# A change to a kernel

A Trainium2 kernel in raw Bass. Each change is traced through the code before it is run; then its result is given, and at the end why.

## The inputs

From the reference program:

~~~python
D_MODEL = 1024
BATCH = 1
SEQ = 256
DEPTH = 1
MEM_LEN = 256
GLA_HEADS = 4
GLA_DK = 64
GLA_DV = 128
GLA_RANK = 16
GLA_TAU = 16.0
GLA_CHUNK = 64
GLA_QK = GLA_HEADS * GLA_DK
GLA_V = GLA_HEADS * GLA_DV
FOX_HEADS = 4
FOX_HD = 128
FOX_W = FOX_HEADS * FOX_HD
FOX_BLOCK = 128
MEM_HEADS = 4
MEM_HD = 128
MEM_W = MEM_HEADS * MEM_HD
N_BRANCH = 3
BRANCH_W = 512
D_FF = -(-8 * D_MODEL // (3 * 256)) * 256
EPS = 1e-6
IN_SIZES = (GLA_QK, GLA_QK, GLA_V, GLA_V, GLA_RANK,
            FOX_W, FOX_W, FOX_W, FOX_HEADS,
            MEM_W,
            N_BRANCH * D_MODEL)
IN_WIDTH = sum(IN_SIZES)
IN_OFFSETS = tuple(int(o) for o in np.cumsum(IN_SIZES)[:-1])
DEPTH_2 = 2
N_MIXERS = 2
NORM_EPS = 1e-6
NEG = -1e30
D_FF_2 = 4 * D_MODEL
RET_HEADS = 4
RET_DK = D_MODEL // RET_HEADS
RET_DV = 2 * RET_DK
RET_CHUNK = 128
RET_THETA = 10000.0
RET_IN = 2 * RET_HEADS * RET_DK + 2 * RET_HEADS * RET_DV
MOBA_HEADS = 8
MOBA_DH = D_MODEL // MOBA_HEADS
MOBA_BLOCK = 256
def setup_inputs(seed=0):
    out = dict(first_inputs(seed))
    for name, value in second_inputs(seed + 1).items():
        if name != "x":
            out[name + "_2"] = value
    return out
def setup_inputs(seed=0):
    import zlib
    import numpy as np
    out = dict(_drawn_inputs(seed))
    spreads = {}
    factors = {'g_gla_out': 35.448,
     'b_fox_f': 26.056,
     'g_fox_q': 104.588,
     'g_fox_k': 107.333,
     'g_mem': 8.0,
     'g_mem_q': 8.0,
     'g_mem_k': 8.0,
     'ln_mlp_post_1_2': 21.488,
     'b_gla_a': 3.072,
     'g_ffn': 8.0,
     'ln_mix_post_0_2': 42.184,
     'ln_mlp_pre_0_2': 37.408,
     'ln_mlp_post_0_2': 40.816,
     'ln_mix_pre_1_2': 3.489,
     'ln_mix_post_1_2': 44.016,
     'ln_mix_pre_0_2': 4.31,
     'ln_mlp_pre_1_2': 8.0}
    for name, (base, spread) in spreads.items():
        noise = np.random.default_rng([zlib.crc32(name.encode()), seed]).standard_normal(out[name].shape)
        drawn = base * np.exp(spread * noise) if base else spread * noise
        out[name] = __import__('jax').numpy.asarray(drawn.astype(out[name].dtype))
    for name, factor in factors.items():
        out[name] = (out[name] * factor).astype(out[name].dtype)
    return out
~~~

## The kernel

This version passes the check below. Parts that the changes do not touch are left out, as marked.

~~~python
from contextlib import ExitStack
import numpy as np
import concourse.bass as bass
from concourse import mybir
F32 = mybir.dt.float32
F32R = mybir.dt.float32r
U32 = mybir.dt.uint32
EXP_AND_LN = 6
ALU = mybir.AluOpType
ACT = mybir.ActivationFunctionType
AX = mybir.AxisListType
P = 128
TOK = 256
D = 1024
DK = D // P
C = 512
EPS = 1e-6
# ... lines 18 to 22 left out
HD = 128
RING = 4
# ... lines 25 to 28 left out
def plan():
    G, U, kts = {}, {}, []
    def unit(name, widths):
        U[name] = len(U)
        G[name] = len(kts)
        kts.extend(widths)
# ... lines 35 to 64 left out
G, U, KTS = plan()
NG = len(KTS)
UNITS = list(U)
GEND = {n: (G[UNITS[k + 1]] if k + 1 < len(UNITS) else NG) for k, n in enumerate(UNITS)}
def plan_drain():
    drain, count = {}, {"act": 0, "dve": 0}
    for n in UNITS:
        by = "dve" if n.startswith(("gate", "branch", "wout", "ffd", "reto", "down", "mobao")) else "act"
# ... lines 73 to 76 left out
TOGETHER = [("branch_gla1", "branch_fox1"), ("wout0", "wout1"), ("mobao0", "mobao1")]
def reads(name, t):
    for a, b in TOGETHER:
        if name in (a, b):
            return DRAIN[a][1] + 2 * t + (name == b) + 1
    return DRAIN[name][1] + t + 1
MOBA_COLS = [0, 1024, 512, 1536, 2048, 2560]
IN_COLS = {"gqk": 0, "gv": 512, "gg": 1024, "fq": 1552, "fk": 2064, "fv": 2576, "mq": 3092}
GATE_COL = {"gla": 3604, "fox": 3604 + D, "mem": 3604 + 2 * D}
BRANCH_ROW = {"gla": 0, "fox": 1, "mem": 2}
def plan_aux():
    plan, used = {}, [0] * 4
    def use(name, banks, first=0):
        for b, bank in enumerate(banks):
# ... lines 91 to 145 left out
    use("x5T", [0, 1, 2, 3])
    for n in range(8):
# ... lines 148 to 153 stand in the diff
    i = np.arange(P)[None, :]
    same = (s // 64) == (i // 64)
# ... lines 156 to 173 left out
def rotary_tables():
# ... lines 175 to 184 left out
    tiles = lambda a: a.reshape(2, P, -1).transpose(1, 0, 2)
# ... lines 186 to 218 left out
def build(nc, wstream, x_in, mem_in, cpack, gpack, wsmall, w_a2, b_a, b_fox, b_gate, post, rett, mobat, dmask, out):
    ctx = ExitStack()
    with ctx:
# ... lines 222 to 229 left out
        xTh = at("xTh", [P, DK, TOK], 104, F32R)
        xTl = at("xTl", [P, DK, TOK], 112, F32R)
# ... lines 232 to 242 left out
        MQ = at("MQ", [P, 2, C], R + 28)
        GQK = at("GQK", [P, 2, C], R + 32)
        FQ = at("FQ", [P, 2, C], R + 24)
        FK = at("FK", [P, 2, C], R + 28)
# ... lines 247 to 250 left out
        GV = at("GV", [P, 2, C], R + 44)
# ... lines 252 to 260 left out
        mqT = at("mqT", [P, 4, TOK], R + 52)
# ... lines 262 to 271 left out
        go = at("go", [P, 2, C], R + 72)
# ... lines 273 to 286 left out
        RG = at("RG", [P, 4, 2, C], R + 48)
# ... lines 288 to 291 left out
        rge = at("rge", [P, 2, C], 127)
# ... lines 293 to 299 left out
        BQ = at("BQ", [P, 2, 2, C], R)
        BK = at("BK", [P, 2, 2, C], R + 8)
# ... lines 302 to 304 left out
        bqT = at("bqT", [P, 8, TOK], R + 24)
        bkT = at("bkT", [P, 8, TOK], R + 32)
# ... lines 307 to 313 left out
        def K(name, a=0, b=None):
            o, w = CONST[name]
            return cst[:, o + a:o + (w if b is None else b)]
# ... lines 317 to 319 left out
        def S(name, a=0, b=None):
            o, w = SCAL[name]
            return sc[:, o + a:o + (w if b is None else b)]
        ident = K("ident")
        sems = {}
        def sem(name):
            if name not in sems:
                sems[name] = ctx.enter_context(nc.semaphore(name))
            return sems[name]
# ... lines 329 to 332 left out
        half_done = sem("half_done")
# ... lines 334 to 340 left out
        def wait_unit(eng, name, t):
            if t == 0:
                eng.wait_ge(half_done, U[name] + 1)
            else:
                eng.wait_ge(gran_used, GEND[name])
        def wait_drained(eng, name, t):
            eng.wait_ge(drained[DRAIN[name][0]], reads(name, t))
        def ss_count(p, n, t):
            return 2 * t + n + 1 if p == "p4" else 2 * n + t + 1
        def bank(name, t):
            return ps[2 * (U[name] % 2) + t][:, :]
        def wait_aux(eng, name, b=0):
            k, n = AUX[(name, b)]
            eng.wait_ge(aux_ready[k], n)
            return aux[k]
# ... lines 356 to 358 left out
        def free(ins, name, b=0):
            return ins.then_inc(aux_free[AUX[(name, b)][0]], 1)
# ... lines 361 to 383 left out
                    sp.dma_start(out_rows[:, t, n * C:(n + 1) * C], x[:, t, n * C:(n + 1) * C]).then_inc(sem("out_done"), 16)
            sp.wait_ge(sem("out_done"), 64)
# ... lines 386 to 404 stand in the diff
            pool.dma_start(wsm[:, :, :], wsmall).then_inc(sem("small_in"), 16)
            pool.dma_start(wa2[:, :], w_a2).then_inc(sem("small_in"), 16)
            pool.dma_start(brow[:, :], b_a).then_inc(sem("small_in"), 16)
            pool.dma_start(S("b_fox"), b_fox.broadcast_to([P, 4])).then_inc(sem("small_in"), 16)
            pool.wait_ge(sem("cst_in"), 16)
# ... lines 410 to 416 stand in the diff
            for e in range(3):
                nc.gpsimd.tensor_tensor(gla_e[:, 1 + e, :, :], gla_e[:, 1 + e, :, :],
                                        GQK[:, :, 0:256] if e == 0 else GQK[:, :, 256:512],
                                        ALU.mult).then_inc(sem("gla_in"), 1)
            pool.wait_ge(sem("gg_rec"), 1)
            wait_drained(pool, "gg", 1)
# ... lines 423 to 438 stand in the diff
                    if k >= 2:
                        wait_drained(pool, GATES[k - 2], 1)
                    c0 = BRANCH_ROW[b] * D + n * C
                    pool.dma_start(grow[:, (k % 2) * C:(k % 2 + 1) * C], b_gate[:, c0:c0 + C].broadcast_to([P, C]))\
                        .then_inc(sem(f"bias{k % 2}"), 16)
            power("x1", 2)
            def swiglu(n, count):
                pool.wait_ge(sem("lsig_ready"), count + 2)
                gup = gu[:, n % 2, :, 0:256]
                nc.gpsimd.tensor_tensor(gup, gup, gu[:, n % 2, :, 256:512], ALU.mult).then_inc(sem("ff_prod"), 1)
                pool.wait_ge(sem("ff_prod"), count + 1)
                pool.wait_ge(sem("ff_rec"), count + 1)
                nc.gpsimd.tensor_tensor(gup, gup, fe[:, n % 2, :, :], ALU.mult).then_inc(sem("ff_h"), 1)
# ... lines 452 to 459 left out
            for h in range(4):
                wait_drained(pool, f"ret{8 + h}", 1)
                pool.wait_ge(sem("rg_rec"), h + 1)
                nc.gpsimd.tensor_tensor(RG[:, h, :, :], RG[:, h, :, :], rge[:, :, :], ALU.mult).then_inc(sem("rg_silu"), 1)
# ... lines 464 to 466 left out
            pool.dma_start(grow[:, :], post[0:1, :].broadcast_to([P, D])).then_inc(sem("post_in"), 16)
            def after_mix(p, xk, nxt):
                for t in range(2):
                    pool.wait_ge(sem(f"{p}_var"), t + 1)
                    nc.gpsimd.tensor_tensor(S(f"{p}_rstd", t, t + 1), S(f"{p}_var", t, t + 1),
                                            K("minus_half"), ALU.pow).then_inc(sem(f"{p}_rstd"), 1)
                if nxt is not None:
                    pool.wait_ge(drained["dve"], nxt[1])
                    pool.dma_start(grow[:, :], post[nxt[0]:nxt[0] + 1, :].broadcast_to([P, D])).then_inc(sem("post_in"), 16)
                    power(xk, 2)
            def squares(m):
                def one(n, count):
                    pool.wait_ge(drained["act"], 2 * count + (DRAIN[f"up{m}_0"][1] + 2))
                    h = hrow[:, n % 2, :, :]
                    nc.gpsimd.tensor_tensor(h, h, h, ALU.mult).then_inc(sem(f"h{m}_rows"), 1)
# ... lines 482 to 492 left out
            def rope(k, unit, rows, key):
# ... lines 494 to 497 left out
                for m, (half, f) in enumerate(((0, cos), (1, sin), (1, cos), (0, sin))):
                    nc.gpsimd.tensor_tensor(btmp[:, m, :, :, :], halves[half], f, ALU.mult).then_inc(sem("rope_part"), 1)
                pool.wait_ge(sem("rope_part"), 4 * k + 4)
                nc.gpsimd.tensor_tensor(halves[0], btmp[:, 0, :, :, :], btmp[:, 1, :, :, :], ALU.subtract).then_inc(sem("rope_half"), 1)
                nc.gpsimd.tensor_tensor(halves[1], btmp[:, 2, :, :, :], btmp[:, 3, :, :, :], ALU.add).then_inc(sem(key), 1)
                pool.wait_ge(sem("rope_half"), k + 1)
                pool.wait_ge(sem(key), k // 2 + 1)
# ... lines 505 to 511 left out
        def _(pe):
# ... lines 513 to 521 left out
            def granule(slot, lo_value, th, tl, kts, pair, first, last, read_out):
                pe.wait_ge(lo_ready, lo_value)
                for t in range(2):
                    if first:
                        read_out(t)
                    mm = half_granule(slot, th, tl, kts, pair, t, first, last)
                    if t == 0 and last:
                        mm.then_inc(half_done, 1)
                mm.then_inc(gran_used, 1)
            def bank_read(name):
                def wait(t):
                    if U[name] >= 2:
                        wait_drained(pe, UNITS[U[name] - 2], t)
                return wait
            def kts_of(name, g):
                k0 = sum(KTS[G[name]:g])
                return range(k0, k0 + KTS[g])
            def product(name, operand, before=None, leave=0):
                th, tl = operand
                for g in range(G[name], GEND[name] - leave):
                    if before and g - G[name] in before:
                        before[g - G[name]]()
                    granule(g % RING, g + 1, th, tl, kts_of(name, g), U[name] % 2, g == G[name], g == GEND[name] - 1,
                            bank_read(name))
            def tile_by_tile(steps, before, steps0=None, ready=None):
# ... lines 547 to 576 left out
            def turn_rows(name, rows, b):
                turn(name, b, [(kk * TOK + t * P, rows[:, t, (2 * b + kk) * P:(2 * b + kk + 1) * P])
                               for kk in range(2) for t in range(2)])
# ... lines 580 to 603 left out
            product("mk", (memTh, memTl), before={0: lambda: wait_operand("memT", (0, 1)), 1: turn_x})
# ... lines 605 to 637 left out
            for name, mat in (("cum", "chunk_upto"), ("suf", "chunk_after")):
                o = open_aux(name)
                for t in range(2):
                    mm = nc.tensor.matmul(o[:, t * 256:(t + 1) * 256], K(mat), gla_e[:, 0, t, :], start=True, stop=True)
                done(mm, name)
            o = open_aux("dec")
            for pr in range(2):
                for t in range(2):
# ... lines 646 to 655 stand in the diff
            product("gg", (xTh, xTl))
            wait_read(pe, "gqT")
# ... lines 658 to 668 left out
            wait_drained(pe, "gv", 1)
# ... lines 670 to 705 left out
            def turn_probs(name, h, pr, key, causal=False):
                pe.wait_ge(sem(key), 2 * h + 2)
# ... lines 708 to 716 left out
            wait_operand("mqT", range(2))
# ... lines 718 to 804 left out
            with pe.Fori(1, 5) as i:
                for n in (1, 2):
                    ff_unit(n, i)
# ... lines 808 to 814 stand in the diff
                return go_on
            product("ffd0", (ffTh, ffTl), before={q: ff_ready(q) for q in range(6)})
            product("ffd1", (ffTh, ffTl), leave=RING)
            tile_by_tile(steps_of(["ffd1"], (ffTh, ffTl)), {(1, 1): next_tile("x2T", x, added("ffd1"), 0)})
            begin(["ret0", "ret1"], "x2T", x, added("ffd1"))
            product("ret2", (xTh, xTl))
            def turn_rot(name, rows, key, j):
                pe.wait_ge(sem(key), j + 1)
# ... lines 823 to 857 left out
            product("ret8", (xTh, xTl))
            ret_out(2)
            ret_out(3)
            product("ret9", (xTh, xTl))
            product("ret10", (xTh, xTl))
            def turn_ret(h):
                pe.wait_ge(sem("ry_rows"), 2 * h + 2)
# ... lines 865 to 872 stand in the diff
                    if 1 <= h < 3:
                        turn_ret(h + 1)
                    wait_operand(f"ryT{h}", range(2))
                return go_on
            product("reto0", (ryTh, ryTl), before={h: ret_half0(h) for h in range(4)})
            tile_by_tile(steps_of(["reto1"], (ryTh, ryTl)), {(1, 2): next_tile("x3T", x, rows_ready("x3"), 0)})
            def mlp(m, xname, after):
                begin([f"up{m}_0", f"up{m}_1"], f"{xname}T", x, rows_ready(xname))
# ... lines 881 to 906 left out
                def before(q):
# ... lines 908 to 918 left out
            product("moba2", (xTh, xTl))
            def turn_moba(name, rows, key, j):
                pe.wait_ge(sem(key), j + 1)
                for b in range(2):
                    turn_rows(f"{name}{j}", rows[:, j, :, :], b)
            turn_moba("bqT", BQ, "bq_rot", 0)
            turn_moba("bkT", BK, "bk_rot", 0)
            product("moba3", (xTh, xTl))
            wait_operand("bqT0", range(2))
# ... lines 928 to 937 stand in the diff
                wait_operand("bqT1", range(2))
                wait_operand("bkT1", range(2))
                for h in range(4):
                    scores("bsc", h, bqT, bkT, 4)
            product("moba5", (xTh, xTl), before={1: second_scores})
# ... lines 943 to 945 left out
            wait_drained(pe, "moba4", 1)
# ... lines 947 to 959 left out
        def _(act):
# ... lines 961 to 971 left out
            def split(g, i=None):
                if g >= NG:
                    return
                slot, nk = g % RING, KTS[g]
                land, used = 16 * (g // RING + 1), g + 1 - RING
                act.wait_ge(landed[slot], land if i is None else i * 16 + land)
                if g >= RING:
                    act.wait_ge(gran_used, used if i is None else i * RING + used)
                nc.scalar.activation(Wh[:, slot, 0:nk, :], raw[:, slot, 0:nk, :], ACT.Copy).then_inc(hi_ready, 1)
            def unit(name, read_out=None, *urgent):
                for g in range(G[name], GEND[name] - 1):
                    split(g + RING)
                if read_out:
                    read_out()
                for step in urgent:
                    step()
# ... lines 988 to 994 stand in the diff
                                             scale=S(f"{key}_rstd", t, t + 1)).then_inc(drained["act"], 1)
                return go
            def high(name, b, dst, kts, gain=None):
                o = wait_aux(act, name, b)
                if gain is None:
                    nc.scalar.activation(dst[:, kts[0]:kts[-1] + 1, :], o[:, 0:TOK * len(kts)], ACT.Copy)\
                        .then_inc(sem(f"{name}_hi"), 1)
                    return
                for j, kt in enumerate(kts):
                    nc.scalar.activation(dst[:, kt, :], o[:, j * TOK:(j + 1) * TOK], ACT.Copy,
                                         scale=gcol(gain, kt)).then_inc(sem(f"{name}_hi"), 1)
            def high_tile(name, t, dst, gain=None):
                for b in (2 * t, 2 * t + 1):
                    o = wait_aux(act, name, b)
                    k0 = 4 * (b - 2 * t)
                    if gain is None:
                        nc.scalar.activation(dst[:, k0:k0 + 4, t * P:(t + 1) * P], o[:, :].rearrange("p (k t) -> p k t", t=P),
                                             ACT.Copy).then_inc(sem(f"{name}_hi"), 1)
                        continue
                    for j in range(4):
                        nc.scalar.activation(dst[:, k0 + j, t * P:(t + 1) * P], o[:, j * P:(j + 1) * P], ACT.Copy,
                                             scale=gcol(gain, k0 + j)).then_inc(sem(f"{name}_hi"), 1)
# ... lines 1017 to 1028 left out
            def square(scratch, src, total, signal, count, scale=1.0):
                if squared:
                    act.wait_ge(*squared.pop())
                nc.scalar.activation(scratch, src, ACT.Square, scale=scale, accum_out=total).then_inc(signal, 1)
                squared.append((signal, count))
            def square_sums(key, rows_of, scratch):
                for t in range(2):
                    square(scratch, rows_of[:, t, :], S(f"{key}_ss", t, t + 1), sem(f"{key}_ss"), t + 1)
# ... lines 1037 to 1049 left out
            nc.scalar.activation(wsmh[:, :, :], wsm[:, :, :], ACT.Copy).then_inc(sem("wsm_hi"), 1)
# ... lines 1051 to 1067 left out
            link(nc.scalar.activation(gla_e[:, 2, :, :], gla_e[:, 1, :, :], ACT.Exp, scale=-1.0))
            nc.scalar.activation(gla_e[:, 3, :, :], gla_e[:, 2, :, :], ACT.Ln, bias=1.0).then_inc(sem("gla_l"), 1)
            unit("gqk", rows("gqk", lambda t: GQK[:, t, :], "x0"))
            tau = 1.0 / 16.0
            o = wait_aux(act, "cum")
            nc.scalar.activation(gla_e[:, 1, :, :], o[:, :], ACT.Exp, scale=tau)
            free(nc.scalar.activation(gla_e[:, 2, :, :], o[:, :], ACT.Exp, scale=-tau), "cum")
            o = wait_aux(act, "suf")
# ... lines 1076 to 1090 stand in the diff
                    nc.scalar.activation(GG[:, t, :], bank("gg", t), ACT.Copy,
                                         scale=S("x0_rstd", t, t + 1)).then_inc(drained["act"], 1)
                wait_drained(act, "gg", 1)
# ... lines 1094 to 1096 left out
            unit("fq", rows("fq", lambda t: FQ[:, t, :], "x0"))
# ... lines 1098 to 1124 left out
            def gate_log(b, n, tiles=(0, 1)):
                def go():
# ... lines 1127 to 1140 left out
            def fq_turned():
                act.wait_ge(sem("q_gains"), 2)
# ... lines 1143 to 1180 left out
            def ff(n, i=None):
# ... lines 1182 to 1186 left out
                for t in range(2):
                    if t == 0:
                        act.wait_ge(half_done, count + (U["ffn0"] + 1))
                    else:
                        act.wait_ge(gran_used, GEND[name] if i is None else i * RING + GEND[name])
                    o = bank(name, t)
                    nc.scalar.activation(fe[:, n % 2, t, :], o[:, 0:256], ACT.Abs,
                                         scale=S("x1_rstd", t, t + 1)).then_inc(sem("ff_abs"), 1)
                    nc.scalar.activation(gu[:, n % 2, t, :], o[:, :], ACT.Copy,
                                         scale=S("x1_rstd", t, t + 1)).then_inc(drained["act"], 1)
                act.wait_ge(sem("ff_abs"), count * 2 + 2)
                nc.scalar.activation(fe[:, n % 2, :, :], fe[:, n % 2, :, :], ACT.Exp, scale=-1.0).then_inc(sem("ff_exp"), 1)
                act.wait_ge(sem("ff_exp"), count + 1)
                nc.scalar.activation(fe[:, n % 2, :, :], fe[:, n % 2, :, :], ACT.Ln, bias=1.0).then_inc(sem("log_ready"), 1)
                split(GEND[name] - 1 + RING, i)
                act.wait_ge(sem("lsig_ready"), count + 2)
                nc.scalar.activation(fe[:, n % 2, :, :], fe[:, n % 2, :, :], ACT.Exp).then_inc(sem("ff_rec"), 1)
            def ff_high(n, i=None):
                k, use = AUX[(f"ffT{n}", 0)]
                act.wait_ge(aux_ready[k], use if i is None else i + use)
# ... lines 1207 to 1213 stand in the diff
            ff(2)
            ff_high(1)
            with act.Fori(1, 5) as i:
# ... lines 1217 to 1226 stand in the diff
            wait_drained(act, "ffd1", 1)
            square_sums("x2", x, junk2[:, :])
            for j in range(2):
                unit(f"ret{j}", rows(f"ret{j}", lambda t: RQ[:, t, j * C:(j + 1) * C], "x2"))
            unit("ret2", rows("ret2", lambda t: RK[:, t, 0:C], "x2"))
            def rq_turned(j):
                for b in range(2):
                    o = wait_aux(act, f"rqT{j}", b)
                    nc.scalar.activation(rqT[:, 4 * j + 2 * b:4 * j + 2 * b + 2, :], o[:, :], ACT.Copy)\
# ... lines 1236 to 1241 left out
            def gate_rows(h):
                def go():
                    act.wait_ge(sem("rk_rot"), 2)
                    if h:
                        act.wait_ge(sem("rg_silu"), h)
                    for t in range(2):
                        wait_unit(act, f"ret{8 + h}", t)
                        o = bank(f"ret{8 + h}", t)
                        nc.scalar.activation(rge[:, t, :], o[:, :], ACT.Abs, scale=S("x2_rstd", t, t + 1))
                        nc.scalar.activation(RG[:, h, t, :], o[:, :], ACT.Copy,
                                             scale=S("x2_rstd", t, t + 1)).then_inc(drained["act"], 1)
                    if h < 3:
                        gate_log_rows(h)
                return go
            def gate_log_rows(h):
                wait_drained(act, f"ret{8 + h}", 1)
                log_part(rge[:, :, :])
            def ret_rows(h):
                for t in range(2):
                    o = wait_aux(act, f"ro{h}", t)
# ... lines 1262 to 1268 stand in the diff
            ret_rows(1)
            unit("ret8", gate_rows(0))
            sigmoid(rge[:, :, :], 13, sem("rg_rec"))
            ret_rows(2)
            ret_rows(3)
            unit("ret9", gate_rows(1))
            sigmoid(rge[:, :, :], 14, sem("rg_rec"))
            unit("ret10", gate_rows(2))
            sigmoid(rge[:, :, :], 15, sem("rg_rec"))
            def ry_high(h):
                for b in range(2):
                    k, use = AUX[(f"ryT{h}", b)]
# ... lines 1281 to 1288 stand in the diff
                    ry_high(h + 1)
                if h < 3:
                    split(G["reto0"] + h + RING)
            def down_squares(p, name, n, tiles=(0, 1)):
                for t in tiles:
                    wait_unit(act, name, t)
                    square(junk[:, 0:C], bank(name, t), S(f"{p}_ss", 2 * t + n, 2 * t + n + 1), sem(f"{p}_ss"), ss_count(p, n, t),
                           scale=D ** -0.5)
            down_squares("p2", "reto0", 0)
            split(G["reto0"] + 3 + RING)
            cross(GEND["reto1"], "x3T", "mpre0", lambda t: down_squares("p2", "reto1", 1, (t,)))
            def mlp(m, xname, p, after, gain):
                act.wait_ge(sem(f"{xname}_rows"), 4)
                square_sums(xname, x, junk[:, :])
                def up(n, i=None):
# ... lines 1304 to 1306 left out
                    for t in range(2):
                        if t == 0:
                            act.wait_ge(half_done, count + (U[f"up{m}_0"] + 1))
                        else:
                            act.wait_ge(gran_used, GEND[name] if i is None else i * RING + GEND[name])
                        nc.scalar.activation(hrow[:, n % 2, t, :], bank(name, t), ACT.Relu,
                                             scale=S(f"{xname}_rstd", t, t + 1)).then_inc(drained["act"], 1)
                    split(GEND[name] - 1 + RING, i)
                def h_high(n, i=None):
                    dst = hTh[:, :, :].rearrange("p (n b k) t -> p n b k t", b=2, k=2)
                    for b in range(2):
                        k, use = AUX[(f"h{m}T{n % 2}", b)]
                        use += (n - n % 2) // 2
# ... lines 1320 to 1326 stand in the diff
                with act.Fori(1, 4) as i:
                    up(0, i)
# ... lines 1329 to 1333 left out
                for g in range(G[f"down{m}_0"] + 1, GEND[f"down{m}_0"] - 1):
# ... lines 1335 to 1349 left out
            def bq_turned(j):
                for b in range(2):
                    o = wait_aux(act, f"bqT{j}", b)
                    free(nc.scalar.activation(bqT[:, 4 * j + 2 * b:4 * j + 2 * b + 2, :], o[:, :], ACT.Copy,
                                              scale=float(HD) ** -0.5), f"bqT{j}", b)
# ... lines 1355 to 1393 left out
        def _(dve):
# ... lines 1395 to 1399 left out
            def split(g, i=None):
                if g >= NG:
                    return
                slot, nk = g % RING, KTS[g]
                dve.wait_ge(hi_ready, g + 1 if i is None else i * RING + (g + 1))
                nc.vector.tensor_tensor(Wl[:, slot, 0:nk, :], raw[:, slot, 0:nk, :], Wh[:, slot, 0:nk, :].bitcast(F32),
                                        ALU.subtract).then_inc(lo_ready, 1)
            def unit(name, read_out=None, *urgent):
                for g in range(G[name], GEND[name] - 1):
                    split(g + RING)
                if read_out:
                    read_out()
                for step in urgent:
                    step()
                split(GEND[name] - 1 + RING)
# ... lines 1415 to 1446 left out
            def cross(g, name, gain, rows):
                rows(0)
                split(g)
                low_tile(name, 0, xTl, xTh, gain)
# ... lines 1451 to 1454 left out
                low_tile(name, 1, xTl, xTh, gain)
            def per_kt(o, n):
                return o[:, 0:n * TOK].rearrange("p (k t) -> p k t", t=TOK)
# ... lines 1458 to 1469 stand in the diff
                    .then_inc(sem("lsig_ready"), 1)
            def x_stats(k):
                power_in(k, 2, D, 2)
            def turned(name, b, dst, scale=None):
                o = wait_aux(dve, name, b)
                if scale is None:
                    free(nc.vector.tensor_copy(dst, o[:, :]), name, b)
                else:
                    free(nc.vector.tensor_scalar(dst, o[:, :], scale, None, ALU.mult), name, b)
# ... lines 1479 to 1487 left out
            power_in("mem", 2, D, 2)
# ... lines 1489 to 1491 left out
            nc.vector.tensor_scalar(S("gmq_s"), gcol("g_mq"), float(HD) ** -0.5, None, ALU.mult).then_inc(sem("q_gains"), 1)
            nc.vector.tensor_scalar(S("gfq_s"), gcol("g_fq"), float(HD) ** -0.5, None, ALU.mult).then_inc(sem("q_gains"), 1)
            x_stats("x0")
            unit("mk")
            head_sums("mk")
# ... lines 1497 to 1503 stand in the diff
                for t in range(2):
                    i = nc.vector.scalar_tensor_tensor(out=S("ffz", 4 * t, 4 * t + 4), in0=o[:, 32 * t + 16:32 * t + 20],
                                                       scalar=S("x0_rstd", t, t + 1), in1=S("b_fox"), op0=ALU.mult, op1=ALU.add)
                    if t == 1:
                        free(i, "small")
# ... lines 1509 to 1512 left out
                nc.vector.tensor_scalar(S("nlf"), S("lf"), -1.0, None, ALU.mult).then_inc(sem("nlf"), 1)
# ... lines 1514 to 1560 left out
            def normed(k, h, pr, rec, total, widths):
                link(nc.vector.reciprocal(rec(0, 2), total(0, 2)))
                for t in range(2):
                    v = pr[:, h % 4, t, 0:widths[t]]
                    nc.vector.tensor_scalar(v, v, rec(t, t + 1), None, ALU.mult).then_inc(sem(f"{k}_prob"), 1)
# ... lines 1566 to 1570 left out
            def gate_rows(b, n):
                def go():
                    k = 3 * n + BRANCHES.index(b)
                    dve.wait_ge(sem(f"bias{k % 2}"), 16 * (k // 2 + 1))
                    for t in range(2):
                        wait_unit(dve, f"gate_{b}{n}", t)
                        nc.vector.scalar_tensor_tensor(out=gate[b][:, t, :], in0=bank(f"gate_{b}{n}", t),
                                                       scalar=S("x0_rstd", t, t + 1), in1=grow[:, (k % 2) * C:(k % 2 + 1) * C],
                                                       op0=ALU.mult, op1=ALU.add).then_inc(sem("gate_z"), 1)
                    for t in (0, 1) if (b, n) != ("mem", 0) else (0,):
                        gate_lsig(b, n, t)
                return go
# ... lines 1583 to 1587 left out
            def branch_rows(b, n):
                def go(tiles=(0, 1)):
                    dve.wait_ge(sem("gate_rec"), 3 * n + BRANCHES.index(b) + 1)
                    for t in tiles:
# ... lines 1592 to 1596 left out
                        if b != "mem":
# ... lines 1598 to 1600 left out
                            nc.vector.tensor_tensor(m, m, gate[b][:, t, :], ALU.add).then_inc(sem("merged"), 1)
# ... lines 1602 to 1658 left out
            def add_rows(name, n):
                def go(tiles=(0, 1)):
                    for t in tiles:
                        wait_unit(dve, name, t)
                        v = x[:, t, n * C:(n + 1) * C]
                        nc.vector.tensor_tensor(v, bank(name, t), v, ALU.add).then_inc(drained["dve"], 1)
# ... lines 1665 to 1675 left out
            def ff_low(n, i=None):
                k, use = AUX[(f"ffT{n}", 0)]
                count = n if i is None else i * 2 + n
                dve.wait_ge(sem("ffT_hi"), count + 1)
                lo = ffTl[:, :, :].rearrange("p (n k) t -> p n k t", k=2)
                hi = f32(ffTh).rearrange("p (n k) t -> p n k t", k=2)
                nc.vector.tensor_tensor(lo[:, count, :, :], per_kt(aux[k], 2), hi[:, count, :, :], ALU.subtract)\
                    .then_inc(aux_free[k], 1)
            ff(0)
            ff(1)
            ff_low(0)
            ff(2)
            ff_low(1)
            with dve.Fori(1, 5) as i:
# ... lines 1690 to 1699 stand in the diff
                split(g + RING)
            cross(GEND["ffd1"], "x2T", "pre0", lambda t: add_rows("ffd1", 1)((t,)))
            x_stats("x2")
            dve.wait_ge(sem("rtab_in"), 16)
            def rotate(rows, j, key):
                def go():
                    wait_drained(dve, f"ret{j + (2 if key == 'rk_rot' else 0)}", 1)
# ... lines 1707 to 1715 left out
                    nc.vector.tensor_tensor(xs, xs, ts, ALU.add).then_inc(sem(key), 1)
                    dve.wait_ge(sem(key), j + 1)
# ... lines 1718 to 1735 left out
            def ry_rows(h):
                dve.wait_ge(sem("rg_silu"), h + 1)
                for t in range(2):
                    nc.vector.scalar_tensor_tensor(out=RO[:, t, h, :], in0=RO[:, t, h, :],
                                                   scalar=S("ro_rstd", 2 * h + t, 2 * h + t + 1), in1=RG[:, h, t, :],
                                                   op0=ALU.mult, op1=ALU.mult).then_inc(sem("ry_rows"), 1)
            def ry_low(h):
                for b in range(2):
                    k, _ = AUX[(f"ryT{h}", b)]
                    dve.wait_ge(sem("ryT_hi"), 2 * h + b + 1)
                    kt = 4 * h + 2 * b
                    nc.vector.tensor_tensor(ryTl[:, kt:kt + 2, :], per_kt(aux[k], 2), f32(ryTh)[:, kt:kt + 2, :],
                                            ALU.subtract).then_inc(aux_free[k], 1)
            unit("ret8", lambda: log_sigmoid(rge[:, :, :], RG[:, 0, :, :], 13))
# ... lines 1750 to 1764 stand in the diff
                    ry_low(h + 2)
                split(G["reto0"] + h + RING)
            def gained(p, name, n, k):
                def go(tiles=(0, 1)):
                    dve.wait_ge(sem("post_in"), 16 * k)
                    for t in tiles:
                        dve.wait_ge(sem(f"{p}_ss"), ss_count(p, n, t))
                        nc.vector.tensor_tensor(ygs(p)[:, t, n * C:(n + 1) * C], bank(name, t), grow[:, n * C:(n + 1) * C],
                                                ALU.mult).then_inc(drained["dve"], 1)
# ... lines 1774 to 1785 stand in the diff
                    for n in range(2):
                        v = x[:, t, n * C:(n + 1) * C]
                        nc.vector.scalar_tensor_tensor(out=v, in0=ygs(p)[:, t, n * C:(n + 1) * C], scalar=S(f"{p}_rstd", t, t + 1),
                                                       in1=v, op0=ALU.mult, op1=ALU.add).then_inc(sem(f"{xname}_rows"), 1)
            gained("p2", "reto0", 0, 1)()
# ... lines 1791 to 1796 stand in the diff
            cross(GEND["reto1"], "x3T", "mpre0", normed_rows("p2", "reto1", 1, "x3"))
            def mlp(m, xname, p, after, gain, post_k):
                x_stats(xname)
                def up(n, i=None):
                    name = f"up{m}_{n}"
                    split(G[name] + RING, i)
                    split(GEND[name] - 1 + RING, i)
# ... lines 1804 to 1839 left out
            def bk_turned(j):
                for b in range(2):
                    turned(f"bkT{j}", b, bkT[:, 4 * j + 2 * b:4 * j + 2 * b + 2, :])
            def masked_max(h):
# ... lines 1844 to 1852 left out
                nc.vector.tensor_scalar(b, nm, NEG, None, ALU.add).then_inc(sem("b_max"), 1)
            def moba_probs(h):
# ... lines 1855 to 1857 left out
                link(nc.vector.scalar_tensor_tensor(out=S("bs_l", *ks), in0=S("bs_b", *ks), scalar=float(TOK), in1=S("bs_sum", *ks),
                                                    op0=ALU.mult, op1=ALU.add))
                link(nc.vector.reciprocal(S("bs_rec", *ks), S("bs_l", *ks)))
                for t in range(2):
                    v = pr[:, h % 4, t, :]
                    nc.vector.tensor_scalar(v, v, S("bs_b", 2 * h + t, 2 * h + t + 1), S("bs_rec", 2 * h + t, 2 * h + t + 1),
                                            ALU.add, ALU.mult).then_inc(sem("b_prob"), 1)
            bk_turned(0)
            unit("moba3")
            for h in range(4):
# ... lines 1868 to 1877 stand in the diff
                for h in range(4, 8):
                    masked_max(h)
# ... lines 1880 to 1896 left out
    I = {k: np.asarray(v) for k, v in inputs.items()}
# ... lines 1898 to 1946 left out
~~~

## The check

Each version is built for the chip and then run in the instruction-level simulator with its race detector on. The run must end, and the outputs must be finite and agree with the reference within bounds. A version can fail by a data race, a semaphore race, a deadlock, NaN or inf, wrong values, a read of memory that it has not written, or a refusal by the build. The simulator fills memory that was never written with NaN and refuses most reads of bytes that still belong to an earlier tile. The race detector takes semaphore waits and drains, with what follows from them, as order. Queue order serves between TensorE's matmuls and transposes, except in the row-tile case below; on another engine it does not order a compute instruction's write after an earlier compute instruction's read, whatever the distance. It also counts as data races, when nothing orders them, two engines on one PSUM bank and 32-partition quadrant, reads included; two matmuls from different row tiles of one tiling mode into one bank and quadrant; and two Pool instructions in which different Q7 cores both read or both write the same 16 partitions, the cores being counted from each operand's start partition. A wait on an engine's compute instruction covers its earlier compute instructions. Most reads of SBUF or PSUM bytes last written under another tensor's name are refused, padding included.

## Change 1, to the kernel above

~~~diff
--- before.py
+++ after.py
@@ -148,6 +148,8 @@
         use(f"h1T{n}", [2 * n % 4, 2 * n % 4 + 1])
     return plan
 AUX = plan_aux()
+NORMS = {key: n + 1 for n, key in enumerate(
+    ("mem", "x0", "mk", "mq", "go", "fq", "fk", "x1", "x2", "ro", "x3", "x4", "x5"))}
 CONST = {}
 def pack_constants():
     s = np.arange(P)[:, None]
@@ -386,19 +388,19 @@
         @block.gpsimd
         def _(pool):
             def power(key, n):
-                pool.wait_ge(sem(f"{key}_var"), 1)
+                pool.wait_ge(sem("norm_var"), NORMS[key])
                 nc.gpsimd.tensor_tensor(S(f"{key}_rstd", 0, n), S(f"{key}_var", 0, n),
-                                        K("minus_half").broadcast_to([P, n]), ALU.pow).then_inc(sem(f"{key}_rstd"), 1)
+                                        K("minus_half").broadcast_to([P, n]), ALU.pow).then_inc(sem("norm_rstd"), 1)
             def per_head(rows):
                 return rows[:, :, :].rearrange("p t (h d) -> p (t h) d", d=HD)
             def times_head(rows, key):
-                pool.wait_ge(sem(f"{key}_rstd"), 1)
+                pool.wait_ge(sem("norm_rstd"), NORMS[key])
                 v = per_head(rows)
                 return nc.gpsimd.tensor_tensor(v, v, S(f"{key}_rstd").unsqueeze(2).broadcast_to([P, 8, HD]), ALU.mult)
             def head_norm(key, unit, rows, before):
                 wait_drained(pool, unit, 1)
                 if before:
-                    pool.wait_ge(sem(before), 1)
+                    pool.wait_ge(sem("norm_var"), NORMS[before])
                 nc.gpsimd.tensor_tensor(sq[:, :, :], rows[:, :, :], rows[:, :, :], ALU.mult).then_inc(sem(f"{key}_sq"), 1)
                 power(key, 8)
                 times_head(rows, key).then_inc(sem(f"{key}_unit"), 1)
@@ -410,7 +412,7 @@
             power("mem", 2)
             power("x0", 2)
             head_norm("mk", "mk", MK, None)
-            head_norm("mq", "mq", MQ, "mk_var")
+            head_norm("mq", "mq", MQ, "mk")
             wait_drained(pool, "gqk", 1)
             wait_read(pool, "cum")
             wait_read(pool, "suf")
@@ -423,16 +425,16 @@
             nc.gpsimd.tensor_tensor(GG[:, :, :], GG[:, :, :], gexp[:, :, :], ALU.mult).then_inc(sem("gg_silu"), 1)
             for t in range(2):
                 wait_read(pool, "o", t)
-            pool.wait_ge(sem("mq_var"), 1)
+            pool.wait_ge(sem("norm_var"), NORMS["mq"])
             nc.gpsimd.tensor_tensor(sq[:, :, :], go[:, :, :], go[:, :, :], ALU.mult).then_inc(sem("go_sq"), 1)
             power("go", 8)
             pool.wait_ge(sem("gg_silu"), 1)
             nc.gpsimd.tensor_tensor(GG[:, :, :], go[:, :, :], GG[:, :, :], ALU.mult).then_inc(sem("go_gated"), 1)
             pool.wait_ge(sem("go_gated"), 1)
             times_head(GG, "go").then_inc(sem("go_unit"), 1)
-            head_norm("fq", "fq", FQ, "go_var")
-            head_norm("fk", "fk", FK, "fq_var")
-            pool.wait_ge(sem("fk_var"), 1)
+            head_norm("fq", "fq", FQ, "go")
+            head_norm("fk", "fk", FK, "fq")
+            pool.wait_ge(sem("norm_var"), NORMS["fk"])
             for n in range(2):
                 for q, b in enumerate(BRANCHES):
                     k = 3 * n + q
@@ -646,10 +648,11 @@
                     mm = nc.tensor.matmul(o[:, 4 * pr + 2 * t:4 * pr + 2 * t + 2], gla_e[:, 0, t, pr * P:(pr + 1) * P],
                                           K("half"), start=True, stop=True)
             done(mm, "dec")
-            pe.wait_ge(sem("mq_unit"), 1)
-            for b in range(2):
-                turn_rows("mqT", MQ, b)
-            product("gv", (xTh, xTl))
+            def turn_mq():
+                pe.wait_ge(sem("mq_unit"), 1)
+                for b in range(2):
+                    turn_rows("mqT", MQ, b)
+            product("gv", (xTh, xTl), before={1: turn_mq})
             for name, e in (("gqT", 1), ("gkT", 2)):
                 pe.wait_ge(sem("gla_in"), e)
                 turn_rows(name, gla_e[:, e, :, :], 0)
@@ -808,7 +811,7 @@
                     ff_turned(n - 1, i)
             def ff_ready(q):
                 def go_on():
-                    if q == 1:
+                    if q == 3:
                         ff_turned(10)
                     for n in range(2 * q, min(2 * q + 2, FFN // 256)):
                         wait_operand(f"ffT{n}", (0,))
@@ -865,8 +868,7 @@
                 for b in range(2):
                     turn(f"ryT{h}", b, [(kk * TOK + t * P, RO[:, t, h, (2 * b + kk) * P:(2 * b + kk + 1) * P])
                                         for kk in range(2) for t in range(2)])
-            turn_ret(0)
-            product("ret11", (xTh, xTl))
+            product("ret11", (xTh, xTl), before={1: lambda: turn_ret(0)})
             turn_ret(1)
             def ret_half0(h):
                 def go_on():
@@ -928,10 +930,8 @@
             wait_operand("bkT0", range(2))
             for h in range(4):
                 scores("bsc", h, bqT, bkT)
-            def turn_second():
-                turn_moba("bqT", BQ, "bq_rot", 1)
-                turn_moba("bkT", BK, "bk_rot", 1)
-            product("moba4", (xTh, xTl), before={1: turn_second})
+            product("moba4", (xTh, xTl), before={1: lambda: turn_moba("bqT", BQ, "bq_rot", 1)})
+            turn_moba("bkT", BK, "bk_rot", 1)
             for h in range(4):
                 turn_probs("bpT", h, bprob, "b_prob")
             def second_scores():
@@ -988,7 +988,7 @@
                 split(GEND[name] - 1 + RING)
             def rows(name, dst, key):
                 def go():
-                    act.wait_ge(sem(f"{key}_rstd"), 1)
+                    act.wait_ge(sem("norm_rstd"), NORMS[key])
                     for t in range(2):
                         wait_unit(act, name, t)
                         nc.scalar.activation(dst(t), bank(name, t), ACT.Copy,
@@ -1076,15 +1076,16 @@
             free(nc.scalar.activation(gla_e[:, 3, :, :], o[:, :], ACT.Exp, scale=tau), "suf")
             o = wait_aux(act, "dec")
             free(nc.scalar.activation(S("dec"), o[:, 0:8], ACT.Exp, scale=tau), "dec")
-            act.wait_ge(sem("q_gains"), 1)
-            for b in range(2):
-                o = wait_aux(act, "mqT", b)
-                free(nc.scalar.activation(mqT[:, 2 * b:2 * b + 2, :], o[:, :], ACT.Copy, scale=S("gmq_s")), "mqT", b)
-            unit("gv", rows("gv", lambda t: GV[:, t, :], "x0"))
+            def mq_turned():
+                act.wait_ge(sem("q_gains"), 1)
+                for b in range(2):
+                    o = wait_aux(act, "mqT", b)
+                    free(nc.scalar.activation(mqT[:, 2 * b:2 * b + 2, :], o[:, :], ACT.Copy, scale=S("gmq_s")), "mqT", b)
+            unit("gv", mq_turned, rows("gv", lambda t: GV[:, t, :], "x0"))
             o = wait_aux(act, "gqT")
             free(nc.scalar.activation(gqT[:, :, :], o[:, :], ACT.Copy, scale=64.0 ** -0.5), "gqT")
             def gg_rows():
-                act.wait_ge(sem("x0_rstd"), 1)
+                act.wait_ge(sem("norm_rstd"), NORMS["x0"])
                 for t in range(2):
                     wait_unit(act, "gg", t)
                     nc.scalar.activation(gexp[:, t, :], bank("gg", t), ACT.Abs, scale=S("x0_rstd", t, t + 1))
@@ -1207,7 +1208,7 @@
                 dst = ffTh[:, :, :].rearrange("p (n k) t -> p n k t", k=2)
                 nc.scalar.activation(dst[:, n if i is None else i * 2 + n, :, :], aux[k][:, :], ACT.Copy)\
                     .then_inc(sem("ffT_hi"), 1)
-            act.wait_ge(sem("x1_rstd"), 1)
+            act.wait_ge(sem("norm_rstd"), NORMS["x1"])
             ff(0)
             ff(1)
             ff_high(0)
@@ -1217,10 +1218,10 @@
                 for n in (1, 2):
                     ff(n, i)
                     ff_high(n - 1, i)
-            split(G["ffd0"] + RING)
-            ff_high(10)
-            for g in range(G["ffd0"] + 1, GEND["ffd0"]):
+            for g in range(G["ffd0"], GEND["ffd0"]):
                 split(g + RING)
+                if g == G["ffd0"] + 2:
+                    ff_high(10)
             for g in range(G["ffd1"], GEND["ffd1"] - RING):
                 split(g + RING)
             cross(GEND["ffd1"], "x2T", "pre0")
@@ -1262,7 +1263,7 @@
                     nc.scalar.activation(RO[:, t, h, :], o[:, :], ACT.Copy)
                     k, n = AUX[(f"ro{h}", t)]
                     square(junk[:, 0:C], o[:, :], S("ro_ss", 2 * h + t, 2 * h + t + 1), aux_free[k], n)
-            act.wait_ge(sem("x2_rstd"), 1)
+            act.wait_ge(sem("norm_rstd"), NORMS["x2"])
             for h in range(4):
                 wait_read(act, "rsc", h)
             ret_rows(0)
@@ -1281,8 +1282,7 @@
                     act.wait_ge(aux_ready[k], use)
                     nc.scalar.activation(ryTh[:, 4 * h + 2 * b:4 * h + 2 * b + 2, :], aux[k][:, :], ACT.Copy)\
                         .then_inc(sem("ryT_hi"), 1)
-            ry_high(0)
-            unit("ret11", gate_rows(3), lambda: ry_high(1), lambda: gate_log_rows(3))
+            unit("ret11", lambda: ry_high(0), gate_rows(3), lambda: ry_high(1), lambda: gate_log_rows(3))
             sigmoid(rge[:, :, :], 16, sem("rg_rec"))
             for h in range(4):
                 if 1 <= h < 3:
@@ -1320,7 +1320,7 @@
                         act.wait_ge(aux_ready[k], use if i is None else i + use)
                         nc.scalar.activation(dst[:, n if i is None else i * 2 + n, b, :, :], aux[k][:, :], ACT.Copy)\
                             .then_inc(sem(f"h{m}T_hi"), 1)
-                act.wait_ge(sem(f"{xname}_rstd"), 1)
+                act.wait_ge(sem("norm_rstd"), NORMS[xname])
                 up(0)
                 up(1)
                 h_high(0)
@@ -1458,12 +1458,12 @@
             def power_in(key, n, width, need):
                 dve.wait_ge(sem(f"{key}_ss"), need)
                 nc.vector.tensor_scalar(S(f"{key}_var", 0, n), S(f"{key}_ss", 0, n), 1.0 / width, EPS, ALU.mult, ALU.add)\
-                    .then_inc(sem(f"{key}_var"), 1)
+                    .then_inc(sem("norm_var"), 1)
             def head_sums(key):
                 dve.wait_ge(sem(f"{key}_sq"), 1)
                 link(nc.vector.tensor_reduce(S(f"{key}_ss"), sq[:, :, :].rearrange("p t (h d) -> p (t h) d", d=HD), AX.X, ALU.add))
                 nc.vector.tensor_scalar(S(f"{key}_var"), S(f"{key}_ss"), 1.0 / HD, EPS, ALU.mult, ALU.add)\
-                    .then_inc(sem(f"{key}_var"), 1)
+                    .then_inc(sem("norm_var"), 1)
             def log_sigmoid(rows, z, count):
                 dve.wait_ge(sem("log_ready"), count)
                 nc.vector.scalar_tensor_tensor(out=rows, in0=z, scalar=0.0, in1=rows, op0=ALU.min, op1=ALU.subtract)\
@@ -1497,7 +1497,7 @@
             def narrow():
                 o = wait_aux(dve, "small")
                 dve.wait_ge(sem("small_in"), 64)
-                dve.wait_ge(sem("x0_rstd"), 1)
+                dve.wait_ge(sem("norm_rstd"), NORMS["x0"])
                 for t in range(2):
                     nc.vector.tensor_scalar(S("ga", 16 * t, 16 * t + 16), o[:, 32 * t:32 * t + 16], S("x0_rstd", t, t + 1), None,
                                             ALU.mult).then_inc(sem("ga_rows"), 1)
@@ -1690,10 +1690,10 @@
                 for n in (1, 2):
                     ff(n, i)
                     ff_low(n - 1, i)
-            split(G["ffd0"] + RING)
-            ff_low(10)
-            for g in range(G["ffd0"] + 1, GEND["ffd0"] - 1):
+            for g in range(G["ffd0"], GEND["ffd0"] - 1):
                 split(g + RING)
+                if g == G["ffd0"] + 2:
+                    ff_low(10)
             add_rows("ffd0", 0)()
             split(GEND["ffd0"] - 1 + RING)
             for g in range(G["ffd1"], GEND["ffd1"] - RING):
@@ -1750,15 +1750,14 @@
             for h in range(4):
                 for t in range(2):
                     wait_read(dve, f"ro{h}", t)
-            nc.vector.tensor_scalar(S("ro_var"), S("ro_ss"), 1.0 / C, EPS, ALU.mult, ALU.add).then_inc(sem("ro_var"), 1)
+            nc.vector.tensor_scalar(S("ro_var"), S("ro_ss"), 1.0 / C, EPS, ALU.mult, ALU.add).then_inc(sem("norm_var"), 1)
             unit("ret9", lambda: log_sigmoid(rge[:, :, :], RG[:, 1, :, :], 14))
-            dve.wait_ge(sem("ro_rstd"), 1)
+            dve.wait_ge(sem("norm_rstd"), NORMS["ro"])
             ry_rows(0)
             unit("ret10", lambda: log_sigmoid(rge[:, :, :], RG[:, 2, :, :], 15))
             ry_rows(1)
-            ry_low(0)
             ry_rows(2)
-            unit("ret11", lambda: ry_low(1), lambda: log_sigmoid(rge[:, :, :], RG[:, 3, :, :], 16))
+            unit("ret11", lambda: ry_low(0), lambda: ry_low(1), lambda: log_sigmoid(rge[:, :, :], RG[:, 3, :, :], 16))
             ry_rows(3)
             for h in range(3):
                 if h < 2:
@@ -1774,12 +1773,12 @@
                 return go
             def ygs(p):
                 return ygr if p in ("p2", "p4") else yg
+            def variance(p, t):
+                dve.wait_ge(sem(f"{p}_ss"), ss_count(p, 1, t))
+                nc.vector.scalar_tensor_tensor(out=S(f"{p}_var", t, t + 1), in0=S(f"{p}_ss", 2 * t, 2 * t + 1), scalar=EPS,
+                                               in1=S(f"{p}_ss", 2 * t + 1, 2 * t + 2), op0=ALU.add,
+                                               op1=ALU.add).then_inc(sem(f"{p}_var"), 1)
             def residual(p, name, xname, tiles=(0, 1)):
-                for t in tiles:
-                    dve.wait_ge(sem(f"{p}_ss"), ss_count(p, 1, t))
-                    nc.vector.scalar_tensor_tensor(out=S(f"{p}_var", t, t + 1), in0=S(f"{p}_ss", 2 * t, 2 * t + 1), scalar=EPS,
-                                                   in1=S(f"{p}_ss", 2 * t + 1, 2 * t + 2), op0=ALU.add,
-                                                   op1=ALU.add).then_inc(sem(f"{p}_var"), 1)
                 for t in tiles:
                     wait_drained(dve, name, t)
                     dve.wait_ge(sem(f"{p}_rstd"), t + 1)
@@ -1791,6 +1790,7 @@
             split(G["reto0"] + 3 + RING)
             def normed_rows(p, name, k, after):
                 def go(t):
+                    variance(p, t)
                     gained(p, name, 1, k)((t,))
                     residual(p, name, after, (t,))
                 return go
@@ -1868,10 +1868,10 @@
                 masked_max(h)
             moba_probs(0)
             moba_probs(1)
-            bk_turned(1)
             moba_probs(2)
             moba_probs(3)
             unit("moba4")
+            bk_turned(1)
             for h in (1, 3):
                 turned("bpT", h, bpT[:, h, :, :])
             def second_max():
~~~

### Trace

1. The hunks, in order.
 - `NORMS` numbers thirteen norms 1 to 13.
 - Pool: `power`, `times_head`, `head_norm` and two direct waits use shared `norm_var` and `norm_rstd`.
 - PE: the `mqT` turns move to before granule 1 of `gv`.
 - PE: `ff_turned(10)` moves from q=1 to q=3.
 - PE: `turn_ret(0)` moves into `ret11`, before granule 1.
 - PE: the `bkT1` turns move behind `moba4`; `bqT1` stays at granule 1.
 - ACT: the `*_rstd` waits change; `mq_turned` goes inside `unit("gv")`; `ff_high(10)` goes after the split for `G["ffd0"]+2`; `ry_high(0)` goes inside `unit("ret11")`.
 - DVE: increments move to `norm_var`; `narrow` waits on `norm_rstd`; `ff_low(10)` moves; `ry_low(0)` moves into `ret11`.
 - DVE: `variance` is split from `residual` and called first in `normed_rows`; `bk_turned(1)` moves behind `unit("moba4")`.

2. Can the shared semaphores count out of order? Every `norm_var` increment is on DVE: `power_in`, `head_sums` and the `ro_var` line, one each. Every `norm_rstd` increment is in Pool's `power`. The first trips are `power("mem")` waiting for 1, `x0` for 2, and `mk` for 3. DVE prints `power_in("mem")`, `x_stats("x0")`, `head_sums("mk")`, giving 1, 2, 3.

3. The middle trips are mq=4, go=5, fq=6, fk=7. Some DVE callers there are left out, but Pool forces their order. `go_sq` is issued only after `norm_var` reaches 4. `head_norm("fq", ..., "go")` squares after 5, and `fk` after 6. Each `head_sums` waits for its own `_sq`, so DVE can only produce this order. Then come x1=8, x2=9, and `ro`=10 after `unit("ret8")`. `mlp` calls `x_stats(xname)`, which gives x3 and later x5, with x4 between them. Each value has one producing engine, and ScalarE/VectorE/GpSimdE queues are strict FIFO by the Trainium skill's PSUM page. No second engine increments either semaphore.

4. Is any reader now released early? `rows(..., "x0")` waits for `norm_rstd` >= 2, which the `x0` power produces. `times_head` waits for its own number before reading the rstd, which also covers Pool's cross-core hazard through a completion wait. `narrow` waits for 2. `ry_rows(0)` is behind `norm_rstd` >= 10. A higher number only covers more earlier instructions. The `sq` rewrite waits for the previous reduction through the following `norm_var`. Nothing is released early.

5. `gv`: could the turn and the splits wait for each other? PE runs granule 0 at `G["gv"]`, then `turn_mq`, then the next granule. With D=1024 there are eight k-tiles; the exact granule width is left out. ACT first does `split(G+4)`, which needs `gran_used` >= G+1, met by granule 0. If the unit has two granules, ACT then enters `mq_turned`, after PE has turned. With more granules, ACT's later splits need granules that PE runs after the turn. The turn itself needs `mq_unit` and free aux banks; `cum` is freed by ACT before the unit, and `foxcum` by DVE. The weights for granule 1 were split four granules earlier. `rows` follows as an `urgent` step and then the last split, so neither order blocks. `mqT` still precedes `gqT` in the aux order.

6. `ffd0`: D_FF = 2816, so there are 11 blocks and 22 k-tiles; PE's callbacks run q=0..5. ACT at g=G+2 does `split(G+6)`, needing `gran_used` >= G+3. PE has run granules 0, 1 and 2, then turns block 10 at q=3. Only then does ACT's `ff_high(10)` need it, and DVE's `ff_low(10)` follows its own split of G+6. Granule 3's weights are slot G+3, prepared by the last split of the preceding unit. The first need of `ffT10` is n=10 at q=5. The chain advances, and `count` 10 stays the eleventh `ffT_hi` increment.

7. `ret11`: PE runs granule 0, `turn_ret(0)` needing `ry_rows` >= 2, granule 1, and `turn_ret(1)` needing 4. DVE has issued `ry_rows(0)`, `(1)` and `(2)` before the unit. Is `ry_rows(2)` stuck without `ry_low(0)`? It waits for `rg_silu` >= 3. Pool gives that after `rg_rec` 3 from `sigmoid(..., 15, ...)`, which precedes ACT's `unit("ret11")`, so it has no dependence on the turn. ACT then does `split`, `ry_high(0)`, `gate_rows(3)`, `ry_high(1)`; DVE does `split`, `ry_low(0)`, `ry_low(1)`. `ryT_hi` >= 2 and >= 4 arrive in that order. `ry_rows(2)` writes head 2 of `RO` while PE reads head 0, which are separate bytes.

8. `moba4`: ACT's moba lines are left out and unchanged. PE turns `bqT1` at granule 1, finishes `moba4`, then turns `bkT1`, then `bpT`. DVE does `moba_probs(2)`, `(3)`, `unit("moba4")`, `bk_turned(1)`, then `bpT` 1 and 3. The unit waits only for `hi_ready`, which follows PE's granules and not `bkT1`. `second_scores` is before granule 1 of `moba5` and waits for `bkT1`, read by DVE just before. The bank order bqT1, bkT1, bpT holds.

9. Does the later `bkT1` turn leave `BK` exposed to the drain of `moba4`? `BK` is [P,2,2,512] fp32, 8 KiB at R+8 to R+16. `bqT` starts at R+24, and R+16 to R+24 leaves 8 KiB that can hold the value rows. Their declaration is left out, and no printed line puts another writer on `BK`. This remains the least visible new lifetime.

10. `variance`: it waits `ss_count(p,1,t)`. For p2 that is 3 at t=0 and 4 at t=1. ACT's order is n0t0, n0t1, n1t0, n1t1, so both columns `2t` and `2t+1` exist. For p4 it is 2 and 4, matching tile order. Pool then gives `p_rstd` at `t+1`, which `residual` awaits before reading. Would `residual` called elsewhere without `variance` starve? The printed call goes through `normed_rows`, which supplies it; the tail of `mlp` is left out and shows nothing either way. Operands are [P,1] SBUF scalars on VectorE, as before.

11. Weighing: no printed line breaks a count, a bank order or a wait cycle. The riskiest new access is PE's later read of `BK`, closed as far as printed by `BK` at R+8 and `bqT` at R+24, with PE order ahead of the `bpT` turns. A left-out bare `residual` call would hang, but nothing shows one. The forecast is that the run ends with correct values.

Verdict before the run: it passes the check (chance of passing: 83 in 100).

### Result

The version passed the check. It also gave the right result on a Trainium2 chip.

## Why change 1 passed

A near version failed with a data race:

~~~text
PsumBankConflict: PSUM bank conflict (core 0): Activation READ(ps0) and the earlier DVE READ(ps0) both use PSUM bank 0, partitions 0-31, and nothing orders them: the earlier instruction is DVE instruction #385 and engine Activation is only synchronized with DVE instructions through #382.
Prior Instruction I-7885 : DVE TensorTensor wait:S[half_done]>=49 out=[dt.float32@ygr_126_set:[[2048, 128], [1, 512]]] in=[dt.float32@ps0_set:[[512, 128], [1, 512]], dt.float32@grow_58_set:[[1024, 128], [1, 512]]] op=AluOpType.mult  update:S[drained_dve]++1
[cut]
~~~

From that version to this one (the hunks that bear on the fault; one other is left out):

~~~diff
--- before.py
+++ after.py
@@ -532,13 +531,8 @@
                         mm.then_inc(half_done, 1)
                 mm.then_inc(gran_used, 1)
-            def wait_squares(name, t):
-                for unit, p in POST_NORM.items():
-                    if name[:-1] == unit:
-                        pe.wait_ge(sem(f"{p}_ss"), ss_count(p, int(name[-1]), t))
             def bank_read(name):
                 def wait(t):
                     if U[name] >= 2:
                         wait_drained(pe, UNITS[U[name] - 2], t)
-                        wait_squares(UNITS[U[name] - 2], t)
                 return wait
             def kts_of(name, g):
@@ -1774,5 +1768,5 @@
                     dve.wait_ge(sem("post_in"), 16 * k)
                     for t in tiles:
-                        wait_unit(dve, name, t)
+                        dve.wait_ge(sem(f"{p}_ss"), ss_count(p, n, t))
                         nc.vector.tensor_tensor(ygs(p)[:, t, n * C:(n + 1) * C], bank(name, t), grow[:, n * C:(n + 1) * C],
                                                 ALU.mult).then_inc(drained["dve"], 1)
@@ -1780,10 +1774,10 @@
             def ygs(p):
                 return ygr if p in ("p2", "p4") else yg
+            def variance(p, t):
+                dve.wait_ge(sem(f"{p}_ss"), ss_count(p, 1, t))
+                nc.vector.scalar_tensor_tensor(out=S(f"{p}_var", t, t + 1), in0=S(f"{p}_ss", 2 * t, 2 * t + 1), scalar=EPS,
+                                               in1=S(f"{p}_ss", 2 * t + 1, 2 * t + 2), op0=ALU.add,
+                                               op1=ALU.add).then_inc(sem(f"{p}_var"), 1)
             def residual(p, name, xname, tiles=(0, 1)):
-                for t in tiles:
-                    dve.wait_ge(sem(f"{p}_ss"), ss_count(p, 1, t))
-                    nc.vector.scalar_tensor_tensor(out=S(f"{p}_var", t, t + 1), in0=S(f"{p}_ss", 2 * t, 2 * t + 1), scalar=EPS,
-                                                   in1=S(f"{p}_ss", 2 * t + 1, 2 * t + 2), op0=ALU.add,
-                                                   op1=ALU.add).then_inc(sem(f"{p}_var"), 1)
                 for t in tiles:
                     wait_drained(dve, name, t)
@@ -1797,4 +1791,5 @@
             def normed_rows(p, name, k, after):
                 def go(t):
+                    variance(p, t)
                     gained(p, name, 1, k)((t,))
                     residual(p, name, after, (t,))
~~~

The easiest place to break was the double read of the `reto`/`down`/`mobao` banks: ACT's `square` in `down_squares` and DVE's multiply in `gained` read the same PSUM bank. In this version `gained` waits with `dve.wait_ge(sem(f"{p}_ss"), ss_count(p, n, t))` before it touches `bank(name, t)`. That count is raised by the very square that reads the bank, so ACT's read ends first. Change 1 moves the same wait for n=1 into `variance(p, t)`, called before `gained`, and keeps the one inside `gained`.

The near version had `wait_unit(dve, name, t)` there instead. That waits only for the matmuls, so both engines are released by one event. The message shows it: the DVE multiply of `ps0` by `grow` into `ygr` carries `wait:S[half_done]>=49` and conflicts with an Activation read of `ps0`. The added `wait_squares` on PE protected only the bank's next writer, not the two readers. The message states the rule, and the Trainium skill's PSUM page agrees: two engines on one bank and quadrant collide, reads included.

The shared norm counters hold because DVE alone raises `norm_var` and Pool's `power` alone raises `norm_rstd`, in `NORMS` order where printed.

The trace in hindsight. The forecast was right. Step 10 came closest: its counts 3 and 4 for p2, 2 and 4 for p4 recount correctly, but it checked only that the columns exist and never asked about ACT and DVE reading one bank, the near version's fault. Steps 3, 5, 8, 9 and 10 leaned on left-out lines: DVE callers, the granule width of `gv`, ACT's moba part, the tensors between `BK` and `bqT`, and the tail of `mlp`. The pass settles in the simulator the doubts about `BK`'s later read and a `residual` call without `variance`; the stated chip run also gave the right result.

To carry over. When a change moves or replaces a wait before a PSUM read, check whether another engine also reads that bank; a wait on the producing matmul, or a guard on the next writer, does not order the two readers.
